# A change to a kernel

A Trainium2 kernel in raw Bass. Each change is traced through the code before it is run; then its result is given, and at the end why.

## The inputs

From the reference program:

~~~python
D_MODEL = 2048
BATCH = 1
SEQ = 512
DEPTH = 1
DEC_BATCH = 1
DEC_SEQ = 32
PAST_LEN = 256
CHUNK = 64
N_META = 16
MIX_WIDTH = D_MODEL
HEAD_DIM = 128
ATTN_WIDTH = MIX_WIDTH // 2
CONV_WIDTH = MIX_WIDTH - ATTN_WIDTH
N_HEADS = ATTN_WIDTH // HEAD_DIM
CONV_GROUP = 128
CONV_K = 3
D_FF = ((8 * D_MODEL // 3 + 255) // 256) * 256
IN_WIDTH = 3 * ATTN_WIDTH + 3 * CONV_WIDTH
SPLITS = [ATTN_WIDTH, 2 * ATTN_WIDTH, 3 * ATTN_WIDTH, 3 * ATTN_WIDTH + CONV_WIDTH, 3 * ATTN_WIDTH + 2 * CONV_WIDTH]
Q_BLOCK = 128
EPS = 1e-6
SB_SCALE = HEAD_DIM ** -0.5
kernel_name = "hymba_stickbreak_shortconv_stream_step"
_drawn_inputs = setup_inputs
def setup_inputs(seed: int = 0) -> dict:
    key = jax.random.key(seed)
    ks = jax.random.split(key, 20)
    f32 = jnp.float32
    def nrm(k, shape, scale):
        return jax.random.normal(k, shape, f32) * scale
    def gain(k, shape):
        return 1.0 + 0.05 * jax.random.normal(k, shape, f32)
    return {
        "x_prompt": nrm(ks[0], (BATCH, SEQ, D_MODEL), 1.0),
        "x_sample": nrm(ks[1], (DEC_BATCH, DEC_SEQ, D_MODEL), 1.0),
        "cache_k": nrm(ks[2], (DEPTH, DEC_BATCH, PAST_LEN, N_HEADS, HEAD_DIM), 1.0),
        "cache_v": nrm(ks[3], (DEPTH, DEC_BATCH, PAST_LEN, N_HEADS, HEAD_DIM), 1.0),
        "state_conv": nrm(ks[4], (DEPTH, DEC_BATCH, CONV_K - 1, CONV_WIDTH), 1.0),
        "meta": nrm(ks[5], (N_META, D_MODEL), 1.0),
        "w_in": nrm(ks[6], (DEPTH, D_MODEL, IN_WIDTH), D_MODEL ** -0.5),
        "w_out": nrm(ks[7], (DEPTH, MIX_WIDTH, D_MODEL), MIX_WIDTH ** -0.5),
        "conv_w": nrm(ks[8], (DEPTH, CONV_K, CONV_WIDTH), CONV_K ** -0.5),
        "g_pre_mix": gain(ks[9], (DEPTH, D_MODEL)),
        "g_post_mix": gain(ks[10], (DEPTH, D_MODEL)),
        "g_attn_out": gain(ks[11], (DEPTH, ATTN_WIDTH)),
        "g_conv_out": gain(ks[12], (DEPTH, CONV_WIDTH)),
        "g_pre_ffn": gain(ks[13], (DEPTH, D_MODEL)),
        "g_post_ffn": gain(ks[14], (DEPTH, D_MODEL)),
        "w_gate": nrm(ks[15], (DEPTH, D_MODEL, D_FF), D_MODEL ** -0.5),
        "w_up": nrm(ks[16], (DEPTH, D_MODEL, D_FF), D_MODEL ** -0.5),
        "w_down": nrm(ks[17], (DEPTH, D_FF, D_MODEL), D_FF ** -0.5),
    }
def setup_inputs(seed=0):
    import zlib
    import numpy as np
    out = dict(_drawn_inputs(seed))
    spreads = {}
    factors = {}
    for name, (base, spread) in spreads.items():
        noise = np.random.default_rng([zlib.crc32(name.encode()), seed]).standard_normal(out[name].shape)
        drawn = base * np.exp(spread * noise) if base else spread * noise
        out[name] = __import__('jax').numpy.asarray(drawn.astype(out[name].dtype))
    for name, factor in factors.items():
        out[name] = (out[name] * factor).astype(out[name].dtype)
    return out
~~~

## The kernel

This version passes the check below. Parts that the changes do not touch are left out, as marked.

~~~python
from contextlib import ExitStack
import concourse.bass as bass
from concourse import mybir
F32 = mybir.dt.float32
F32R = mybir.dt.float32r
ALU = mybir.AluOpType
ACT = mybir.ActivationFunctionType
P = 128
EPS = 1e-6
def build_layer(nc, x_prompt, x_sample, cache_k, cache_v, state_conv, meta, w_in, w_out, conv_w,
                g_pre_mix, g_post_mix, g_attn_out, g_conv_out, g_pre_ffn, g_post_ffn,
                w_gate, w_up, w_down,
# ... lines 13 to 16 left out
    NMETA = meta.shape[0]
    TP = NMETA + SEQ
    TS = x_sample.shape[1]
    T = TP + TS
# ... lines 21 to 25 left out
    GROUPS = conv_w.shape[2] // P
    PAST = cache_k.shape[2]
    DFF = w_gate.shape[2]
# ... lines 29 to 43 left out
    KH = KC // 2
    TH = (T - NMETA) // 2
    TL = 2 * TH
    FF = DFF // P
    STEPS = FF
    RING_T = 4
    B11, B21, T2, T3, T1, T4, B22 = range(7)
    A11, A12, S2, S3, S1, A22, S4 = range(7)
    KBS = [4, 4, 4, 4, 3, 3]
    NQ = KC // 4
    DSTEPS = NQ * len(KBS)
    ALL = STEPS + DSTEPS
    XD = 12
    assert 2 * sum(KBS) == FF and KH == 8 and TL == T - NMETA and max(KBS) == 4
# ... lines 58 to 61 left out
    ZW = B3 + queries_of[3]
# ... lines 63 to 73 left out
    with ExitStack() as ctx:
        slab = ctx.enter_context(nc.sbuf_tensor("slab", [P, 212736 // 4], F32))
        slab_at = nc.sbuf_base - 212736
        def sb_at(name, at, shape, dt=F32):
            return nc.alloc_sbuf_tensor_at(name, shape, dt, offset=slab_at + at)
        def sem(name):
            return ctx.enter_context(nc.semaphore(name))
        act_hi = sb_at("act_hi", 0, [P, KC, T], F32R)
        act_lo = sb_at("act_lo", 35840, [P, KC, T], F32R)
        wide = sb_at("wide", 137216, [P, KC * T])
        wide_c = wide[:, :].rearrange("p (c t) -> p c t", c=KC)
        misc = sb_at("misc", 173056, [P, KC * T])
        resid = misc[:, :].rearrange("p (c t) -> p c t", c=KC)
        RAW = 2 * TK * P
        w_raw = sb_at("w_raw", 104448, [P, RAW + T - NMETA])
        w_hi = sb_at("w_hi", 71680, [P, SLOTS, TK * P], F32R)
        w_lo = sb_at("w_lo", 88064, [P, SLOTS, TK * P], F32R)
        rstd = sb_at("rstd", 208896, [P, T])
        buf_g = sb_at("buf_g", 114816, [P, T])
        buf_e = sb_at("buf_e", 117056, [P, T])
        ff_hi = sb_at("ff_hi", 119296, [P, 4, T], F32R)
        ff_lo = sb_at("ff_lo", 128256, [P, 4, T], F32R)
        ident = sb_at("ident", 211136, [P, P])
        neg1_r = sb_at("neg1", 211648, [P, P], F32R)
        neg1 = neg1_r[:, :].bitcast(F32)
        cols = sb_at("cols", 212160, [P, NCOL])
        eps = sb_at("eps", 212640, [P, 1])
        sq_sums = sb_at("sq_sums", 212672, [P, 2, QB + 1])
        def carve(at, n):
            return misc[:, at:at + n], at + n
        at = 0
        qT, at = carve(at, 564)
        kT, at = carve(at, 564)
        vT, at = carve(at, 564)
        vtok_f, at = carve(at, 2 * 6 * P)
        ktok_f, at = carve(at, 6 * P)
        soft, at = carve(at, ZW)
        relu, at = carve(at, ZW)
        kc_tok_f, at = carve(at, 2 * P)
        kcT, at = carve(at, 2 * P)
        vc_f, at = carve(at, 2 * P)
        uext, at = carve(at, TP + TS + 4)
        ulast_f, at = carve(at, 4 * GROUPS)
        assert at <= KC * T
        vtok = vtok_f.rearrange("p (b j d) -> p b j d", b=2, j=6)
        ktok = ktok_f.rearrange("p (j d) -> p j d", j=6)
        kc_tok = kc_tok_f.rearrange("p (j d) -> p j d", j=2)
        vc = vc_f.rearrange("p (j d) -> p j d", j=2)
        ulast = ulast_f.rearrange("p (a g) -> p a g", a=4)
        xs = sb_at("xs", 0, [P, 7, 2, KH, TH], F32R)
        second_panel = sb_at("second_panel", 104448, [P, KH, 2 * P])
# ... lines 125 to 135 stand in the diff
        hid_lo = sb_at("hid_lo", 193792, [P, 7, TH], F32R)
        hid_hi = sb_at("hid_hi", 201408, [P, 7, TH], F32R)
        HID_OF = {A11: 1, A12: 2, S2: 5, S3: 0, S1: 4, A22: 3, S4: 6}
        xd = sb_at("xd", 0, [P, XD, 2, max(KBS), TH], F32R)
        y_parts = [sb_at("y_left", 104448, [P, KH, TL]), sb_at("y_right", 189440, [P, KH, TL])]
        h2_back = sb_at("h2_back", 52224, [P, KC, TL])
        y_tok = sb_at("y_tok", 0, [P, 4, QB + 1, P])
        y_sq = [sb_at(f"y_sq{j}", 87040 + j * TL * 4, [P, TL]) for j in range(2)]
        y_sq_sum = sb_at("y_sq_sum", 87040 + 2 * TL * 4, [P, TL])
        def y_of(c):
            return y_parts[c // KH][:, c % KH, :]
        ff_scr = [nc.dram_tensor(f"ff_{part}_scr", (P, 7, FF // 2, TH), F32, kind="Internal").ap()
                  for part in ("hi", "lo")]
        sp_hi, sp_lo = (ff[:, :, :].rearrange("p f t -> p (f t)")[:, 0:ZW] for ff in (ff_hi, ff_lo))
# ... lines 150 to 169 left out
        x_loaded = [[sem(f"x_loaded{j}_{h}") for h in range(3)] for j in range(QB + 1)]
# ... lines 171 to 252 left out
        product_done = sem("product_done")
        m1_copied = sem("m1_copied")
        u2_copied = sem("u2_copied")
        m7_copied = sem("m7_copied")
        c11_made = sem("c11_made")
        c22_made = sem("c22_made")
        c21_made = sem("c21_made")
        silu_made = sem("silu_made")
        c12_up = sem("c12_up")
        hid_made = sem("hid_made")
# ... lines 263 to 265 left out
        hid_stored = sem("hid_stored")
        xd_loaded = [sem(f"xd_loaded{j}") for j in range(XD)]
# ... lines 268 to 276 left out
        def tile_no(phase, k):
            per, r, first = phase
            return r * per + first + k
        def known(x):
            return isinstance(x, int)
        def loads_of(phase, k):
            per, r, first = phase
            return r * (per // 2) + (first + k) // 2 + 1
        def tile_used(phase, k):
            per, r, first = phase
            sem_of = (first_used, chunk_done)[k % 2]
            return sem_of, r * (per // 2) + (first + k) // 2 + 1
# ... lines 289 to 308 left out
        def multiply(slot, nk, width, col, x_hi, x_lo, x_at, out, ks, first, last):
# ... lines 310 to 313 left out
            for k in ks:
                for w, x, begins, ends in ((hi, x_hi, first and k == 0, False), (hi, x_lo, False, False),
# ... lines 316 to 325 left out
        LAST = STEPS - 1
        first_pair = [sum(KBS[:b]) for b in range(len(KBS) + 1)]
# ... lines 328 to 335 left out
        def tile_shape(step):
            return (KH, P) if step < STEPS else (KBS[(step - STEPS) // NQ], 2 * P)
# ... lines 338 to 349 left out
        def raw_tile(i):
            step, q = i // 7, i % 7
            if q == T2:
                return t2_of(step)
            half, n = {B11: (0, 0), T1: (0, 0), T3: (0, 1), B21: (1, 0), T4: (1, 0), B22: (1, 1)}[q]
            return block_of_weights(step, half, n)
        def tile_of(ring, i):
            return in_tile(ring[:, i % RING_T, :], i // 7)
        def step_bank(step, letter):
            return ps[:, 4 * (step % 2) + "acb".index(letter), 0:TH]
        def quarter(buf, t, n):
            return buf[:, ((1, 2), (0, 3))[t][n], :]
        def down_banks(d, q):
            pair = {"a": 3 * (d % 2), "c": 1, "b": 2}["acababa"[q]]
            return ps[:, 2 * pair:2 * pair + 2, 0:TH]
# ... lines 365 to 367 left out
        def _(sp):
            xp = x_prompt[0]
            def load_x(h):
                f = slice(x_parts[h] * P, x_parts[h + 1] * P)
                sp.dma_start(x_tok[0][0:NMETA, f], meta[:, f]).then_inc(x_loaded[0][h], 16)
                sp.dma_start(x_tok[0][NMETA:P, f], xp[0:P - NMETA, f]).then_inc(x_loaded[0][h], 16)
                for j in range(1, QB):
                    sp.dma_start(x_tok[j][:, f], xp[j * P - NMETA:(j + 1) * P - NMETA, f])\
                      .then_inc(x_loaded[j][h], 16)
                sp.dma_start(x_tok[QB][0:TAIL, f], xp[SEQ - TAIL:SEQ, f]).then_inc(x_loaded[QB][h], 16)
                sp.dma_start(x_tok[QB][TAIL:TAIL + TS, f], x_sample[0][:, f]).then_inc(x_loaded[QB][h], 16)
            def load(phase, k, src):
                t = tile_no(phase, k)
                if not known(t) or t >= 2:
                    sp.wait_ge(lo_ready, t - 1)
                dst = raw_slot(k).rearrange("p (k n) -> p k n", k=src.shape[-2])
                sp.dma_start(dst, src).then_inc(w_loaded[k % 2], 16)
# ... lines 385 to 404 left out
            for j in range(QB + 1):
                sp.wait_ge(x_loaded[j][2], 32 if j in (0, QB) else 16)
            for c in range(KC):
                if c in (8, 12):
                    load_first(c // 4)
                sp.wait_ge(h_left, c + 1)
                sp.wait_ge(h_right, c + 1)
                sp.dma_start(h_scr[:, c, :], h_ring[:, c % RING, :]).then_inc(h_stored[c % RING], 16)
# ... lines 413 to 425 left out
            sp.wait_ge(mixed, HEADS + GROUPS)
            sp.wait_ge(conv_stored, 32)
            sp.wait_ge(k_stored, 48 * HEADS)
            for j in range(2):
                sp.wait_ge(v_stored[j], 48 * HEADS // 2)
            for j in range(RING):
                sp.wait_ge(h_stored[j], 16 * (KC // RING))
            sp.dma_start(resid, h_scr).then_inc(h_loaded, 16)
            for q in range(2, KC // 2):
                load_out(q)
            def load_panel(step, half):
                _, loaded, _ = panel_of(step, half)
                if step < STEPS:
                    src = gate_up[step % 2][:, KH * half:KH * (half + 1), step // 2 * 2 * P:(step // 2 + 1) * 2 * P]
                else:
                    b, m = (step - STEPS) // NQ, (step - STEPS) % NQ
                    src = w_down_v[:, half, first_pair[b]:first_pair[b + 1], 4 * P * m:4 * P * (m + 1)]
                sp.dma_start(panel_view(step, half), src).then_inc(loaded, 16)
            sp.wait_ge(n1_ready, HEADS + GROUPS)
            load_panel(0, 0)
            sp.wait_ge(lo_ready, T_FF)
            load_panel(0, 1)
            for g in range(KC // 2):
                sp.wait_ge(h2_made, g + 1)
                sp.dma_start(h_scr[:, 2 * g:2 * g + 2, LATE], resid[:, 2 * g:2 * g + 2, LATE])                  .then_inc(h2_stored, 16)
            def store_hidden(j):
# ... lines 452 to 474 stand in the diff
                if step > 2:
                    sp.wait_ge(tile_lo, 7 * (step - 1))
# ... lines 477 to 498 stand in the diff
            for c in range(KC):
                s, f = c % 4, slice(c * P, (c + 1) * P)
                sp.wait_ge(y_copied, c + 1)
                sp.dma_start(y_prompt[0][:, f].rearrange("(j p) n -> p j n", p=P), y_tok[:, s, 0:QB, :])\
                  .then_inc(y_stored[s], 16)
                sp.dma_start(y_sample[0][:, f], y_tok[0:TS, s, QB, :]).then_inc(y_stored[s], 16)
            for s in range(4):
                sp.wait_ge(y_stored[s], 32 * (KC // 4))
        @block.tensor
        def _(pe):
            acts = (act_hi, act_lo)
            halves_of_tile = (list(range(TK // 2)), list(range(TK // 2, TK)))
            def chunk(phase, k, no, points, late=False):
                if not known(no) or no >= 2:
                    pe.wait_ge(chunk_copied, no - 1)
                out = (acc_late if late or phase[0] != PAIR_T else acc)[(k // 2) % 2]
                for half in range(2):
                    pe.wait_ge(lo_ready, tile_no(phase, k + half) + 1)
                    for part in range(2):
                        mm = multiply((k + half) % SLOTS, TK, P, 0, *acts, TK * half, out,
                                      halves_of_tile[part], half == 0, half == 1)
                        if part == 0:
# ... lines 521 to 561 left out
            def row_sums(added_up, made, total, square):
                pe.wait_ge(added_up, KC - 1)
                for part, x in enumerate((total, square)):
                    if part:
                        pe.wait_ge(made, KC)
                    for h, bank in enumerate((bank_a, bank_b)):
                        mm = nc.tensor.matmul(bank[:, 0:LHALF], neg1[:, :], x[:, h * LHALF:(h + 1) * LHALF],
                                              start=part == 0, stop=part == 1)
# ... lines 570 to 657 left out
            def walk(p, u, i, at_point, late, begin=0):
                for c in range(begin, 3):
                    points = [at_point.get(4 * c + m, lambda: None) for m in range(1, 5)]
# ... lines 661 to 690 left out
            def group(p, u, i, first_pair=False):
                last = HEADS - 1
                if first_pair and u == 0:
# ... lines 694 to 699 left out
                else:
                    at_point = {6: lambda: norm_main(i - 1, n2_log, i - 1), 8: lambda: norm_ends(i - 1)}
                    if first_pair:
# ... lines 703 to 710 left out
            for u in range(2):
                group(HEADS // 2, u, HEADS + u, first_pair=True)
# ... lines 713 to 744 left out
            for g in range(KC // 2):
                pe.wait_ge(h2_squared, g + 1)
                for c in (2 * g, 2 * g + 1):
                    for h, bank in enumerate((bank_a, bank_b)):
                        if c == 0:
                            pe.wait_ge(ms_log, 2)
                        mm = nc.tensor.matmul(bank[:, 0:TH], neg1[:, :], h2_sq[:, c, h * TH:(h + 1) * TH],
                                              start=c == 0, stop=c == KC - 1)
            mm.then_inc(ms_ready, 1)
            def product(out, i, x, begins, ends):
                hi, lo = tile_of(t_hi, i), tile_of(t_lo, i)
                for k in range(KH):
                    if i == A11 and k == KH // 2:
                        pe.wait_ge(xs_lo, 2)
                    for w, part in ((hi, 0), (hi, 1), (lo, 0)):
                        mm = nc.tensor.matmul(out, w[:, k, :], xs[:, x, part, k, :],
                                              start=begins and k == 0 and w is hi and part == 0,
                                              stop=k == KH - 1 and w is lo, skip_group_check=True)
                mm.then_inc(product_done, 1)
            xs_needed = {A11: 1, A12: 3, S2: 5, S3: 6, S1: 7, A22: 4, S4: 8}
            for step in range(STEPS):
                j = step // 2
                for q in range(7):
# ... lines 768 to 771 left out
                    if q == B11 and step >= 2:
                        pe.wait_ge(*((silu_made, 4 * j), (c12_up, j))[step % 2])
                    if q == B21 and step >= 2:
                        pe.wait_ge(c11_made, step - 1)
                    if q == T2:
                        pe.wait_ge(m1_copied, step + 1)
                    if q == T3 and step >= 2:
                        pe.wait_ge(c21_made, step - 1)
                    if q == T1:
                        pe.wait_ge(u2_copied, step + 1)
                    if q == T4:
                        pe.wait_ge(m7_copied, step + 1)
                    if q == B22:
                        pe.wait_ge(c22_made, step + 1)
                    product(step_bank(step, "acababa"[q]), i, q, q in (B11, B21, T3), True)
            for d in range(DSTEPS):
                b, m = d // NQ, d % NQ
                for q in range(7):
# ... lines 790 to 792 left out
                    if m == 0:
                        pe.wait_ge(xd_loaded[slot], 32 * ((7 * b + q) // XD + 1))
                    if d == 0:
                        if q == B11:
                            pe.wait_ge(silu_made, 4 * (STEPS // 2))
                        if q == B21:
                            pe.wait_ge(c21_made, STEPS - 1)
                        if q == T3:
                            pe.wait_ge(c12_up, STEPS // 2)
                            pe.wait_ge(c11_made, STEPS)
                    if d == 1 and q == B11:
                        pe.wait_ge(c21_made, STEPS)
# ... lines 805 to 816 left out
                    mm.then_inc(product_done, 1)
# ... lines 818 to 829 left out
        def _(act):
            A = nc.scalar.activation
# ... lines 832 to 847 left out
            def make_rstd(r):
                act.wait_ge(ms_ready, r + 1)
                out = rstd[:, LATE if r else slice(0, T)]
                if r:
                    A(out.rearrange("p (h t) -> p h t", h=2), ps[:, 4:6, 0:LHALF], ACT.Ln,
                      scale=-1.0 / D, bias=eps[:, 0:1]).then_inc(ms_log, 1)
                else:
                    A(out[:, 0:MAIN], bank_a[:, 0:MAIN], ACT.Ln, scale=-1.0 / D, bias=eps[:, 0:1])
                    A(out[:, MAIN:T], bank_b[:, 0:T - MAIN], ACT.Ln, scale=-1.0 / D, bias=eps[:, 0:1])\
                        .then_inc(ms_log, 1)
                act.wait_ge(ms_log, r + 1)
                A(out, out, ACT.Exp, scale=-0.5).then_inc(rstd_ready, 1)
            def load_log_table(r):
                A(sq_sums[:, 1, r:r + 1], eps[:, 0:1], ACT.Ln)
            def norm_log_main(n):
                act.wait_ge(n1_ready, n + 1)
                A(buf_e[:, NMETA:TP], bank_d, ACT.Ln, scale=-1.0 / P, bias=eps[:, 0:1])\
                    .then_inc(n1_log, 1)
            def norm_finish(n, bank=bank_d):
                act.wait_ge(n2_ready, n + 1)
                A(buf_e[:, TP:T], bank[:, 256:256 + TS], ACT.Ln, scale=-1.0 / P, bias=eps[:, 0:1])\
                    .then_inc(n2_log, 1)
                act.wait_ge(n2_log, n + 1)
                A(buf_e[:, LATE], buf_e[:, LATE], ACT.Exp, scale=-0.5).then_inc(norm_ready, 1)
            parts = ((bank_a, 0, 512), (bank_b, 512, 512), (bank_c, B2, ZW - B2))
            def soft_begin(a):
                act.wait_ge(z_ready, a + 1)
                for bank, at_z, n in parts:
                    A(soft[:, at_z:at_z + n], bank[:, 0:n], ACT.Abs)
                for bank, at_z, n in parts:
                    last = A(relu[:, at_z:at_z + n], bank[:, 0:n], ACT.Relu)
                last.then_inc(abs_ready, 1)
            def soft_finish(a):
                act.wait_ge(abs_ready, a + 1)
                A(soft, soft, ACT.Exp, scale=-1.0).then_inc(exp_ready, 1)
                act.wait_ge(exp_ready, a + 1)
                A(soft, soft, ACT.Ln, bias=1.0).then_inc(log_ready, 1)
            def softplus_high(a):
                act.wait_ge(sp_ready, a + 1)
                A(sp_hi, relu, ACT.Copy).then_inc(sp_hi_ready, 1)
            def weights_of(a):
                act.wait_ge(e_ready, a + 1)
                for bank, at_z, n in parts:
                    last = A(soft[:, at_z:at_z + n], bank[:, 0:n], ACT.Exp)
                last.then_inc(w_made, 1)
            def square_mix(src, n, ready):
# ... lines 894 to 896 left out
                A(buf_e[:, LATE], src[:, LATE], ACT.Square).then_inc(sq_ready, 1)
                act.wait_ge(sq_ready, n + 1)
                A(sq_hi, buf_e[:, NMETA:TP], ACT.Copy).then_inc(sq_hi_ready, 1)
            def square_row(src, out, made, added_up, c):
# ... lines 901 to 904 left out
                A(out, src, ACT.Square).then_inc(made, 1)
# ... lines 906 to 911 left out
            def square_x(h, j):
                n = P if j < QB else TAIL + TS
                k = (QB + 1) * h + j
                for part in ((0, 1), (2,))[h]:
                    act.wait_ge(x_loaded[j][part], 32 if j in (0, QB) else 16)
                if k >= 2:
                    act.wait_ge(x_squared, k - 1)
                A(squares_out[0:n, k % 2, :],
# ... lines 920 to 922 left out
            A(rstd[:, 0:1], eps[:, 0:1], ACT.Copy)
            def copy_right(c):
# ... lines 925 to 928 left out
                A(h_ring[:, c % RING, 3 * P:T], ps[:, 3 + 2 * (c % 3), 0:T - 3 * P], ACT.Copy)\
# ... lines 930 to 932 left out
            for c in range(KC):
# ... lines 934 to 940 left out
                A(act_hi[:, c, :], h_ring[:, s, :], ACT.Copy, scale=cols[:, C_PREMIX + c:C_PREMIX + c + 1])\
# ... lines 942 to 983 left out
            def group(p, u, i, first_pair=False):
                last = HEADS - 1
                for s in range(6):
                    if s == 1 and first_pair and u == 0:
# ... lines 988 to 990 left out
                    if first_pair and u == 0:
# ... lines 992 to 1004 left out
                    if first_pair and s == 0:
                        norm_log_main(last)
                    if s == 1:
                        if first_pair:
# ... lines 1009 to 1019 left out
            for u in range(2):
                group(HEADS // 2, u, HEADS + u, first_pair=True)
# ... lines 1022 to 1063 left out
            for g in range(KC // 2):
                act.wait_ge(h2_made, g + 1)
                A(h2_sq[:, 2 * g:2 * g + 2, :], resid[:, 2 * g:2 * g + 2, LATE], ACT.Square).then_inc(h2_squared, 1)
            load_log_table(2)
            def tile_high(i):
                step, q = i // 7, i % 7
                if i >= RING_T:
                    act.wait_ge(product_done, i - RING_T + 1)
                if q in (B11, B21):
                    act.wait_ge(*panel_of(step, q)[1:])
                elif q != B22:
                    act.wait_ge(t_made, 4 * step + {T1: 1, T2: 2, T3: 3, T4: 4}[q])
                nc.scalar.copy(tile_of(t_hi, i), raw_tile(i)).then_inc(tile_hi, 1)
            def x_block(c0, n, t):
                return resid[:, c0:c0 + n, NMETA + t * TH:NMETA + (t + 1) * TH]
            def x_high(x, c0, t, *ready, k=0, n=KH):
                act.wait_ge(*ready)
                nc.scalar.copy(xs[:, x, 0, k:k + n, :], x_block(c0 + k, n, t)).then_inc(xs_hi, 1)
            tile_high(B11)
            make_rstd(2)
            x_high(A11, 0, 0, x_normed, 1, n=KH // 2)
            tile_high(B21)
            x_high(A11, 0, 0, x_normed, 2, k=KH // 2, n=KH // 2)
            x_high(A12, KH, 0, x_normed, 4)
            x_high(A22, KH, 1, x_normed, 4)
            tile_high(T2)
            x_high(S2, 0, 0, s_made, 3)
            def silu(block, ready):
                act.wait_ge(*ready)
                A(block, block, ACT.Silu).then_inc(silu_made, 1)
            def finish_gate(step, j):
# ... lines 1095 to 1110 stand in the diff
                    finish_gate(step - 1, j)
                ahead = 7 * (step + 1)
# ... lines 1113 to 1132 stand in the diff
                    silu(quarter(gate, 1, 1), (c22_made, step + 1))
                tile_high(ahead + 2)
            def square_chunks(d, n):
                for c in (4 * (d % NQ) + 2 * n, 4 * (d % NQ) + 2 * n + 1):
                    if c == KC - 1:
                        load_log_table(3)
                    act.wait_ge(y_added, 7 * d + 6 + n)
                    square_row(y_of(c), y_sq[c % 2][:, :], y_squared, y_sq_added, c)
            for d in range(DSTEPS):
                i = 7 * (STEPS + d)
# ... lines 1143 to 1150 stand in the diff
                square_chunks(DSTEPS - 1, n)
            make_rstd(3)
            for c in range(KC):
                s = c % 4
                act.wait_ge(y_turned, c + 1)
                if c >= 4:
                    act.wait_ge(y_stored[s], 32 * (c // 4))
                A(y_tok[:, s, 0:3, :], ps[:, 2 * s, 0:3 * P].rearrange("p (j f) -> p j f", f=P), ACT.Copy)
                A(y_tok[:, s, 3, :], ps[:, 2 * s + 1, 0:P], ACT.Copy)
                A(y_tok[0:TS, s, QB, :], ps[0:TS, 2 * s + 1, P:2 * P], ACT.Copy)\
                    .then_inc(y_copied, 1)
        @block.vector
        def _(dve):
            V = nc.vector
# ... lines 1165 to 1168 left out
            def copy_chunk(no, par, out, scale=None):
                dve.wait_ge(chunk_done, no + 1)
                if out is qT:
                    ins = V.scalar_tensor_tensor(out=in_halves(out[:, LATE]), in0=acc_late[par],
                                                 scalar=1.0 if scale is None else scale,
                                                 in1=in_halves(rstd[:, LATE]), op0=ALU.mult, op1=ALU.mult)
                else:
                    ins = V.tensor_tensor(in_halves(out[:, 0:T]), acc[par], in_halves(rstd[:, :]), ALU.mult)
                ins.then_inc(chunk_copied, 1)
            def mix(n, src, at_col):
                dve.wait_ge(norm_ready, n + 1)
                out = wide_c[:, bass.ds(n, 1), LATE].rearrange("p c t -> p (c t)")
                V.scalar_tensor_tensor(out=out, in0=src[:, LATE], scalar=column(at_col), in1=buf_e[:, LATE],
                                       op0=ALU.mult, op1=ALU.mult).then_inc(mixed, 1)
# ... lines 1183 to 1192 left out
            def softplus(a):
                dve.wait_ge(log_ready, a + 1)
                V.tensor_tensor(relu, relu, soft, ALU.add).then_inc(sp_made, 1)
# ... lines 1196 to 1202 left out
            def conv(g):
                dve.wait_ge(u_ends, g + 1)
                taps = [column(g + C_CONVW + GROUPS * j) for j in range(3)]
                for j in range(3):
                    if j:
                        dve.wait_ge(conv_step, 4 * g + j)
                    for to, n, at_u in ((0, TP, 0), (TP, TS, TP + 2)):
                        x = uext[:, at_u + j:at_u + j + n]
                        if j == 0:
                            last = V.tensor_scalar(vT[:, to:to + n], x, taps[0], None, ALU.mult)
                        else:
                            last = V.scalar_tensor_tensor(out=vT[:, to:to + n], in0=x, scalar=taps[j],
                                                          in1=vT[:, to:to + n], op0=ALU.mult, op1=ALU.add)
                    last.then_inc(conv_step, 1)
                dve.wait_ge(conv_step, 4 * g + 3)
                V.tensor_tensor(vT[:, LATE], vT[:, LATE], qT[:, LATE], ALU.mult).then_inc(conv_step, 1)
            def conv_input(no, par, g):
                dve.wait_ge(chunk_done, no + 1)
                dve.wait_ge(c_scaled, g + 1)
                V.tensor_tensor(uext[:, 2:2 + HALF], acc[par][:, 0, :], kT[:, 0:HALF], ALU.mult)
                V.tensor_tensor(uext[:, 2 + HALF:2 + TP], acc[par][:, 1, 0:TP - HALF], kT[:, HALF:TP],
                                ALU.mult)
                V.tensor_tensor(uext[:, 4 + TP:4 + T], acc[par][:, 1, TP - HALF:HALF], kT[:, TP:T],
                                ALU.mult).then_inc(chunk_copied, 1)
# ... lines 1227 to 1245 left out
            for c in range(KC):
# ... lines 1247 to 1250 left out
                V.scalar_tensor_tensor(out=act_lo[:, c, :], in0=h_ring[:, s, :], scalar=column(C_PREMIX + c),
                                       in1=act_hi[:, c, :].bitcast(F32), op0=ALU.mult,
# ... lines 1253 to 1256 left out
            def diagonals():
                dve.wait_ge(x_squared, 2 * (QB + 1))
                V.tensor_tensor(sq_sums[:, 0, :], sq_sums[:, 0, :], sq_sums[:, 1, :], ALU.add)\
                    .then_inc(x_summed, 1)
                dve.wait_ge(x_summed, 1)
                for j in range(QB + 1):
                    n = P if j < QB else TAIL + TS
                    ins = V.tensor_scalar(buf_e[0:n, j * P:j * P + n], ident[0:n, 0:n],
                                          sq_sums[0:n, 0, j:j + 1], None, ALU.mult)
# ... lines 1266 to 1309 left out
            def group(p, u, i, first_pair=False):
                last, g, no = HEADS - 1, i - HEADS, 3 * i
                begins = first_pair and u == 0
                for s in range(6):
# ... lines 1314 to 1323 left out
                    if s == 1:
# ... lines 1325 to 1330 left out
                        elif first_pair:
                            mix(last, buf_g[:, :], C_ATTN + last)
                    if s == 3:
                        copy_chunk(no + 1, (3 * u + 1) % 2, kT)
                        dve.wait_ge(chunk_copied, no + 2)
                        V.tensor_tensor(kT[:, 0:T], kT[:, 0:T], rstd[:, :], ALU.mult).then_inc(c_scaled, 1)
# ... lines 1337 to 1350 left out
            for u in range(2):
                group(HEADS // 2, u, HEADS + u, first_pair=True)
# ... lines 1353 to 1370 left out
            def out_round(q, k_from, last=False):
                for k in range(4):
                    if k >= k_from and not (last and k + LEAD >= 4):
                        rest_of_weights((4, q, T_OUT), k + LEAD)
                    if k % 2:
# ... lines 1376 to 1378 left out
                        V.tensor_scalar(in_halves(out), acc_late[k // 2], column(c + C_POSTMIX), None,
                                        ALU.mult).then_inc(chunk_copied, 1)
# ... lines 1381 to 1386 left out
            for g in range(-1, KC // 2):
                if g + 1 < KC // 2:
                    mix_out = wide_c[:, 2 * g + 2:2 * g + 4, LATE]
                    V.tensor_tensor(mix_out, mix_out, rstd[:, LATE].unsqueeze(1).broadcast_to([P, 2, TL]), ALU.mult)                        .then_inc(scaled, 1)
                if g >= 0:
                    dve.wait_ge(scaled, g + 1)
                    h = resid[:, 2 * g:2 * g + 2, LATE]
                    V.tensor_tensor(h, h, wide_c[:, 2 * g:2 * g + 2, LATE], ALU.add).then_inc(h2_made, 1)
            def tile_rest(i):
                dve.wait_ge(tile_hi, i + 1)
                V.tensor_tensor(tile_of(t_lo, i), raw_tile(i), tile_of(t_hi, i).bitcast(F32), ALU.subtract)\
                    .then_inc(tile_lo, 1)
            def combine(step, q):
# ... lines 1400 to 1402 left out
                if q == T2:
# ... lines 1404 to 1407 left out
                out, x, y = {T1: (b11, b12, b11), T2: (t2, b22, b11), T3: (b12, b22, b12), T4: (b21, b21, t2)}[q]
                V.tensor_tensor(out, x, y, ALU.subtract).then_inc(t_made, 1)
            def x_block(c0, t, k=0, n=KH):
                return resid[:, c0 + k:c0 + k + n, NMETA + t * TH:NMETA + (t + 1) * TH]
            def x_rest(x, made, block, k=0, n=KH):
                dve.wait_ge(xs_hi, made)
                V.tensor_tensor(xs[:, x, 1, k:k + n, :], block, xs[:, x, 0, k:k + n, :].bitcast(F32), ALU.subtract)                    .then_inc(xs_lo, 1)
            def normalize(c0):
                for c in range(c0, c0 + 4):
                    last = V.scalar_tensor_tensor(out=resid[:, c, LATE], in0=resid[:, c, LATE],
                                                  scalar=column(c + C_PREFFN), in1=rstd[:, LATE],
                                                  op0=ALU.mult, op1=ALU.mult)
                last.then_inc(x_normed, 1)
            a11, a21 = (x_block(0, t) for t in range(2))
            a12, a22 = (x_block(KH, t) for t in range(2))
            tile_rest(B11)
            combine(0, T1)
            combine(0, T2)
            combine(0, T3)
            dve.wait_ge(rstd_ready, 3)
            dve.wait_ge(h2_stored, 16 * (KC // 2))
            normalize(0)
            x_rest(A11, 1, x_block(0, 0, 0, KH // 2), n=KH // 2)
            normalize(4)
            x_rest(A11, 2, x_block(0, 0, KH // 2, KH // 2), k=KH // 2, n=KH // 2)
            normalize(8)
            normalize(12)
            tile_rest(B21)
            x_rest(A12, 3, a12)
            x_rest(A22, 4, a22)
            V.tensor_tensor(a22, a21, a22, ALU.add).then_inc(s_made, 1)
            V.tensor_tensor(a21, a11, a21, ALU.subtract).then_inc(s_made, 1)
            dve.wait_ge(s_made, 1)
# ... lines 1441 to 1479 stand in the diff
            def hidden_rest(j):
                dve.wait_ge(hid_rounded, j + 1)
                V.tensor_tensor(hid_lo[:, :, :], hid[:, :, :], hid_hi[:, :, :].bitcast(F32), ALU.subtract)\
                    .then_inc(hid_split, 1)
            for step in range(STEPS):
                after_up = step % 2 == 0 and step > 0
                ahead = 7 * (step + 1)
                tile_rest(7 * step + 3)
                combine(step, T4)
                if after_up:
                    times_gate(step - 1)
# ... lines 1491 to 1498 stand in the diff
                    times_gate_rest(step - 1)
                tile_rest(7 * step + 5)
# ... lines 1501 to 1517 stand in the diff
                combine(step + 1, T2)
                tile_rest(ahead + 1)
                c21(step)
                combine(step + 1, T3)
                tile_rest(ahead + 2)
            def take_down(d, q):
                t, n, before = {B11: (0, 0, None), B21: (0, 0, B11), T2: (1, 0, None), T3: (1, 1, None),
                                T1: (1, 1, T3), T4: (1, 0, T2), B22: (0, 1, None)}[q]
                c = 4 * (d % NQ) + 2 * n
                y = y_parts[c // KH][:, c % KH:c % KH + 2, t * TH:(t + 1) * TH]
                dve.wait_ge(product_done, 7 * (STEPS + d) + q + 1)
                if d == KH // 4 and q == B11:
                    dve.wait_ge(hid_stored, 32 * (FF // 2))
                if before is not None:
                    dve.wait_ge(y_added, 7 * d + before + 1)
                elif d >= NQ:
                    dve.wait_ge(y_added, 7 * (d - NQ) + 7)
                if before is None and d < NQ:
                    V.tensor_copy(y, down_banks(d, q)).then_inc(y_added, 1)
                else:
                    V.tensor_tensor(y, down_banks(d, q), y, ALU.add).then_inc(y_added, 1)
            for d in range(DSTEPS):
                step = STEPS + d
                ahead = 7 * (step + 1)
                more = step + 1 < ALL
                if d:
                    take_down(d - 1, B22)
                tile_rest(7 * step + 3)
                combine(step, T4)
# ... lines 1547 to 1553 stand in the diff
                    times_gate_rest(LAST)
                take_down(d, B21)
# ... lines 1556 to 1563 stand in the diff
                    combine(step + 1, T1)
                take_down(d, T1)
                if more:
                    combine(step + 1, T2)
                    tile_rest(ahead + 1)
                take_down(d, T4)
                if more:
                    combine(step + 1, T3)
                    tile_rest(ahead + 2)
            take_down(DSTEPS - 1, B22)
            one_over_rms = rstd[:, LATE]
            def add_to_stream(c):
                dve.wait_ge(y_scaled, c + 1)
                V.tensor_tensor(h2_back[:, c, :], h2_back[:, c, :], y_of(c), ALU.add).then_inc(y_ready[0], 1)
            dve.wait_ge(h2_back_loaded, 16)
            dve.wait_ge(rstd_ready, 4)
            for c in range(-1, KC):
                if c + 1 < KC:
                    V.scalar_tensor_tensor(out=y_of(c + 1), in0=y_of(c + 1),
                                           scalar=column(c + 1 + C_POSTFFN), in1=one_over_rms,
                                           op0=ALU.mult, op1=ALU.mult).then_inc(y_scaled, 1)
                if c >= 0 and y_adder(c) == 0:
                    add_to_stream(c)
        def add_square(pool, total, square, made, added_up, c):
            pool.wait_ge(made, c + 1)
            if c == 0:
                ins = nc.gpsimd.tensor_copy(total, square)
            else:
                pool.wait_ge(added_up, c)
                ins = nc.gpsimd.tensor_tensor(total, total, square, ALU.add)
            ins.then_inc(added_up, 1)
        @block.gpsimd
        def _(pool):
# ... lines 1597 to 1608 left out
            def mask(buf, made, ready, heads):
                pool.wait_ge(x_squared, 2 * (QB + 1))
                pool.wait_ge(made, heads)
                for at_z, n, first in ((0, P, NMETA), (B1, P, 0), (B3, P, 0), (B2, P, 0), (BTT, TAIL, 0),
                                       (BNN, TS, 0)):
                    x = buf[0:n, at_z:at_z + n]
                    last = G.affine_select(out=x, in_=x, compare_op=ALU.is_gt, fill=0.0, base=first,
# ... lines 1616 to 1629 left out
            for c in range(KC):
                if y_adder(c) == 1:
                    pool.wait_ge(y_scaled, c + 1)
                    G.tensor_tensor(h2_back[:, c, :], h2_back[:, c, :], y_of(c), ALU.add).then_inc(y_ready[1], 1)
# ... lines 1634 to 1636 left out
def kernel(**inputs):
# ... lines 1638 to 1645 left out
    _, seq, d = inputs["x_prompt"].shape
    _, ts, _ = inputs["x_sample"].shape
    tp = inputs["meta"].shape[0] + seq
    depth, _, _, heads, hd = inputs["cache_k"].shape
# ... lines 1650 to 1658 left out
~~~

## The check

Each version is built for the chip and then run in the instruction-level simulator with its race detector on. The run must end, and the outputs must be finite and agree with the reference within bounds. A version can fail by a data race, a semaphore race, a deadlock, NaN or inf, wrong values, a read of memory that it has not written, or a refusal by the build. The simulator fills memory that was never written with NaN and refuses most reads of bytes that still belong to an earlier tile.

## Change 1, to the kernel above

~~~diff
--- before.py
+++ after.py
@@ -125,11 +125,10 @@
         panels = [sb_at("panel0", 121856, [P, KH, 2 * P]), sb_at("panel1", 173056, [P, KH, 2 * P]),
                   sb_at("panel2", 181248, [P, KH, 2 * P])]
         t2_raw = sb_at("t2_raw", 130048, [P, KH, P])
-        m1 = sb_at("m1", 134144, [P, TH])
-        u2 = sb_at("u2", 135232, [P, TH])
-        m7 = sb_at("m7", 169984, [P, TH])
-        t_hi = sb_at("t_hi", 137216, [P, RING_T, KH * P], F32R)
-        t_lo = sb_at("t_lo", 153600, [P, RING_T, KH * P], F32R)
+        m1, u2, m7 = ([sb_at(f"{name}_{odd}", (at, at_odd)[odd], [P, TH]) for odd in range(2)]
+                      for name, at, at_odd in (("m1", 134144, 171264), ("u2", 135232, 209024), ("m7", 170176, 136320)))
+        t_hi = sb_at("t_hi", 137408, [P, RING_T, KH * P], F32R)
+        t_lo = sb_at("t_lo", 153792, [P, RING_T, KH * P], F32R)
         h2_sq = sb_at("h2_sq", 35840, [P, KC, TL])
         gate = sb_at("gate", 189440, [P, 4, TH])
         hid = sb_at("hid", 193792, [P, 7, TH])
@@ -452,23 +451,6 @@
                 sp.wait_ge(hid_split, j + 1)
                 for part, src in enumerate((hid_hi, hid_lo)):
                     sp.dma_start(ff_scr[part][:, :, j, :], src[:, :, :].bitcast(F32)).then_inc(hid_stored, 16)
-            def load_hidden(i):
-                b, q = i // 7, i % 7
-                sp.wait_ge(hid_stored, 32 * first_pair[b + 1])
-                for part in range(2):
-                    sp.dma_start(xd[:, i % XD, part, 0:KBS[b], :].bitcast(F32),
-                                 ff_scr[part][:, HID_OF[q], first_pair[b]:first_pair[b + 1], :])\
-                      .then_inc(xd_loaded[i % XD], 16)
-            def load_hidden_after(step, q):
-                if step == LAST and q < 6:
-                    sp.wait_ge(product_done, 7 * step + q + 1)
-                    load_hidden(2 * q)
-                    load_hidden(2 * q + 1)
-                elif step >= STEPS and (step - STEPS) % NQ == NQ - 1:
-                    i = (step - STEPS) // NQ * 7 + q + XD
-                    if i < 7 * len(KBS):
-                        sp.wait_ge(product_done, 7 * step + q + 1)
-                        load_hidden(i)
             for step in range(1, ALL):
                 if step == 2:
                     sp.wait_ge(xs_lo, 8)
@@ -477,22 +459,13 @@
                 if step == 1:
                     sp.wait_ge(tile_lo, T1 + 1)
                 load_panel(step, 0)
-                if step >= LAST + 2:
-                    for q in range(4, 7):
-                        load_hidden_after(step - 2, q)
                 if step > 3 and step % 2 == 0 and step // 2 - 2 < FF // 2:
                     store_hidden(step // 2 - 2)
-                if step >= LAST + 1:
-                    for q in range(2):
-                        load_hidden_after(step - 1, q)
                 if step == 1:
                     sp.wait_ge(xs_lo, 8)
                 else:
                     sp.wait_ge(tile_lo, 7 * (step - 1) + T1 + 1)
                 load_panel(step, 1)
-                if step >= LAST + 1:
-                    for q in range(2, 4):
-                        load_hidden_after(step - 1, q)
                 if step == ALL - NQ + 1:
                     sp.wait_ge(product_done, 7 * (ALL - NQ))
                     sp.dma_start(h2_back[:, :, :], h_scr[:, :, LATE]).then_inc(h2_back_loaded, 16)
@@ -1095,16 +1068,41 @@
                 silu(quarter(gate, 1, 0), (c21_made, step + 1))
                 act.wait_ge(product_done, 7 * step + 7)
                 A(quarter(gate, 0, 1), step_bank(step, "a"), ACT.Silu).then_inc(silu_made, 1)
-            def copy_out(out, step, q, letter, made, free):
+            def copy_out(out, step, q, letter, made):
                 act.wait_ge(product_done, 7 * step + q + 1)
-                if step:
-                    act.wait_ge(free, step)
-                A(out[:, :], step_bank(step, letter), ACT.Copy).then_inc(made, 1)
+                if step >= 2:
+                    if step % 2:
+                        act.wait_ge(hid_made, step // 2)
+                    else:
+                        act.wait_ge({B11: c11_made, T2: c21_made, T3: c22_made}[q], step - 1)
+                A(out[step % 2][:, :], step_bank(step, letter), ACT.Copy).then_inc(made, 1)
             def round_hidden(j):
                 act.wait_ge(hid_summed, 4 * (j + 1))
                 if j:
                     act.wait_ge(hid_stored, 32 * j)
                 nc.scalar.copy(hid_hi[:, :, :], hid[:, :, :]).then_inc(hid_rounded, 1)
+            def load_hidden(i):
+                b, q = i // 7, i % 7
+                act.wait_ge(hid_stored, 32 * first_pair[b + 1])
+                for part in range(2):
+                    act.dma_start(xd[:, i % XD, part, 0:KBS[b], :].bitcast(F32),
+                                  ff_scr[part][:, HID_OF[q], first_pair[b]:first_pair[b + 1], :])\
+                        .then_inc(xd_loaded[i % XD], 16)
+            def load_hidden_after(step, q):
+                first = []
+                if step == LAST:
+                    first = {0: (0, 1), 1: (2, 3), 2: (4, 5), 3: (6,)}.get(q, ())
+                elif step == STEPS + 1 and 0 <= q < 5:
+                    first = (7 + q,)
+                for i in first:
+                    act.wait_ge(product_done, 7 * LAST + i // 2 + 1)
+                    load_hidden(i)
+                d = step - STEPS
+                if d >= 0 and d % NQ == NQ - 1 and 0 <= q < 7:
+                    i = d // NQ * 7 + q + XD
+                    if i < 7 * len(KBS):
+                        act.wait_ge(product_done, 7 * step + q + 1)
+                        load_hidden(i)
             for step in range(STEPS):
                 is_gate, j = step % 2 == 0, step // 2
                 if not is_gate:
@@ -1113,20 +1111,24 @@
                 tile_high(7 * step + 3)
                 if step == 0:
                     x_high(S3, 0, 1, s_made, 2)
-                copy_out(m1, step, B11, "a", m1_copied, c11_made)
+                copy_out(m1, step, B11, "a", m1_copied)
                 tile_high(7 * step + 4)
                 if step == 0:
                     x_high(S1, KH, 1, s_made, 1)
+                load_hidden_after(step, 0)
                 tile_high(7 * step + 5)
-                copy_out(u2, step, T2, "a", u2_copied, c21_made)
+                load_hidden_after(step, 1)
+                if not is_gate and j:
+                    round_hidden(j - 1)
+                copy_out(u2, step, T2, "a", u2_copied)
                 tile_high(7 * step + 6)
+                load_hidden_after(step, 2)
                 if step == 0:
                     act.wait_ge(tile_lo, B22 + 1)
                     x_high(S4, KH, 0, s_made, 4)
-                copy_out(m7, step, T3, "b", m7_copied, c22_made)
-                if is_gate and step:
-                    round_hidden(j - 1)
+                copy_out(m7, step, T3, "b", m7_copied)
                 tile_high(ahead)
+                load_hidden_after(step, 3)
                 tile_high(ahead + 1)
                 if is_gate:
                     silu(quarter(gate, 0, 0), (c11_made, step + 1))
@@ -1143,8 +1145,9 @@
                 for q in range(3, 10):
                     if i + q < 7 * ALL:
                         tile_high(i + q)
-                    if d == 0 and q == 6:
+                    if d == 1 and q == 4:
                         round_hidden(FF // 2 - 1)
+                    load_hidden_after(STEPS + d, q - 4)
                     if d > DSTEPS - NQ and q in (4, 6):
                         square_chunks(d - 1, q // 2 - 2)
             for n in range(2):
@@ -1441,39 +1444,44 @@
             V.tensor_tensor(a11, a22, a11, ALU.subtract).then_inc(s_made, 1)
             tile_rest(T2)
             x_rest(S2, 5, a11)
-            def quarters(step):
-                return hid if step % 2 else gate
+            def sum_of(step, up, t, n):
+                return up[1][:, :] if step % 2 else quarter(gate, t, n)
             def c11(step):
                 dve.wait_ge(product_done, 7 * step + B21 + 1)
                 dve.wait_ge(m1_copied, step + 1)
                 if step >= 2 and step % 2 == 0:
                     dve.wait_ge(hid_made, step // 2)
-                if step >= 3 and step % 2:
-                    dve.wait_ge(hid_stored, 32 * (step // 2))
-                V.tensor_tensor(quarter(quarters(step), 0, 0), step_bank(step, "c"), m1[:, :], ALU.add)\
+                V.tensor_tensor(sum_of(step, m1, 0, 0), step_bank(step, "c"), m1[step % 2][:, :], ALU.add)\
                     .then_inc(c11_made, 1)
             def c22(step):
                 dve.wait_ge(product_done, 7 * step + T1 + 1)
                 dve.wait_ge(m7_copied, step + 1)
-                V.tensor_tensor(quarter(quarters(step), 1, 1), step_bank(step, "a"), m7[:, :], ALU.add)                    .then_inc(c22_made, 1)
+                V.tensor_tensor(sum_of(step, m7, 1, 1), step_bank(step, "a"), m7[step % 2][:, :], ALU.add)\
+                    .then_inc(c22_made, 1)
             def c21(step):
                 dve.wait_ge(product_done, 7 * step + T4 + 1)
                 dve.wait_ge(u2_copied, step + 1)
-                V.tensor_tensor(quarter(quarters(step), 1, 0), step_bank(step, "b"), u2[:, :], ALU.add)                    .then_inc(c21_made, 1)
+                V.tensor_tensor(sum_of(step, u2, 1, 0), step_bank(step, "b"), u2[step % 2][:, :], ALU.add)\
+                    .then_inc(c21_made, 1)
             def times_gate(step):
                 dve.wait_ge(product_done, 7 * step + B22 + 1)
                 dve.wait_ge(silu_made, 4 * (step // 2 + 1))
-                V.tensor_tensor(quarter(hid, 0, 1), step_bank(step, "a"), quarter(gate, 0, 1), ALU.mult)                    .then_inc(c12_up, 1)
+                if step > 1:
+                    dve.wait_ge(hid_stored, 32 * (step // 2))
+                V.tensor_tensor(quarter(hid, 0, 1), step_bank(step, "a"), quarter(gate, 0, 1), ALU.mult)\
+                    .then_inc(c12_up, 1)
             def times_gate_rest(step):
                 dve.wait_ge(c21_made, step + 1)
-                V.tensor_tensor(hid[:, 0:2, :], hid[:, 0:2, :], gate[:, 0:2, :], ALU.mult)
-                V.tensor_tensor(hid[:, 3, :], hid[:, 3, :], gate[:, 3, :], ALU.mult).then_inc(hid_made, 1)
+                V.tensor_tensor(quarter(hid, 0, 0), m1[1][:, :], quarter(gate, 0, 0), ALU.mult)
+                V.tensor_tensor(quarter(hid, 1, 1), m7[1][:, :], quarter(gate, 1, 1), ALU.mult)
+                V.tensor_tensor(quarter(hid, 1, 0), u2[1][:, :], quarter(gate, 1, 0), ALU.mult).then_inc(hid_made, 1)
+            d21, d11, d12, d22, s1, s2, s4 = (hid[:, h, :] for h in range(7))
             def hidden_sums(j):
-                d21, d11, d12, d22, s1, s2, s4 = (hid[:, h, :] for h in range(7))
                 dve.wait_ge(hid_made, j + 1)
                 V.tensor_tensor(s1, d21, d22, ALU.add).then_inc(hid_summed, 1)
                 dve.wait_ge(hid_summed, 4 * j + 1)
                 V.tensor_tensor(d21, d11, d21, ALU.subtract).then_inc(hid_summed, 1)
+            def more_hidden_sums(j):
                 V.tensor_tensor(s2, s1, d11, ALU.subtract).then_inc(hid_summed, 1)
                 dve.wait_ge(hid_summed, 4 * j + 3)
                 V.tensor_tensor(s4, d12, s2, ALU.subtract).then_inc(hid_summed, 1)
@@ -1491,8 +1499,10 @@
                 if step == 0:
                     x_rest(S3, 6, a21)
                 if step % 2 and step > 1:
-                    hidden_rest(step // 2 - 1)
+                    hidden_sums(step // 2 - 1)
                 tile_rest(7 * step + 4)
+                if step % 2 and step > 1:
+                    more_hidden_sums(step // 2 - 1)
                 if step == 0:
                     x_rest(S1, 7, a22)
                 if after_up:
@@ -1501,17 +1511,15 @@
                 if step == 0:
                     dve.wait_ge(s_made, 3)
                     V.tensor_tensor(a12, a12, a11, ALU.subtract).then_inc(s_made, 1)
-                elif step % 2 == 0:
+                else:
                     c11(step)
+                if step % 2 and step > 1:
+                    hidden_rest(step // 2 - 1)
                 tile_rest(7 * step + 6)
                 if step == 0:
                     x_rest(S4, 8, a12)
                     dve.wait_ge(xs_lo, 8)
                     c11(step)
-                if step % 2:
-                    c11(step)
-                if after_up:
-                    hidden_sums(step // 2 - 1)
                 tile_rest(ahead)
                 combine(step + 1, T1)
                 c22(step)
@@ -1547,7 +1555,8 @@
                 if d == 0:
                     times_gate(LAST)
                 if d == 1:
-                    hidden_rest(FF // 2 - 1)
+                    hidden_sums(FF // 2 - 1)
+                    more_hidden_sums(FF // 2 - 1)
                 take_down(d, B11)
                 tile_rest(7 * step + 4)
                 if d == 0:
@@ -1556,8 +1565,8 @@
                 tile_rest(7 * step + 5)
                 take_down(d, T2)
                 tile_rest(7 * step + 6)
-                if d == 0:
-                    hidden_sums(FF // 2 - 1)
+                if d == 1:
+                    hidden_rest(FF // 2 - 1)
                 take_down(d, T3)
                 if more:
                     tile_rest(ahead)
~~~

### Trace

1. The hunks, in order.
- Layout: m1, u2, m7 become pairs by step parity; t_hi, t_lo and m7 move up 192 bytes.
- SP: load_hidden and load_hidden_after go, with their waits on hid_stored and product_done.
- SP loop: the three calls go.
- ACT: copy_out writes out[step % 2] with new waits; the xd loads now issue from ACT.
- ACT gate/up loop: round_hidden(j-1) moves to odd steps; load calls at q = 0..3.
- ACT down loop: round_hidden(21) at d=1, q=4; load calls with q-4.
- DVE: odd-step sums go in place into m1[1], m7[1], u2[1]; the hid_stored wait moves from c11 to times_gate; hidden_sums is split.
- DVE gate/up loop (two hunks): hidden_sums, more_hidden_sums, hidden_rest move to odd steps; c11 moves earlier.
- DVE down loop (two hunks): the same three move to d=1.

2. Sizes. T=560, TH=272, so [P, TH] is 1088 bytes; KC=16, STEPS=44, LAST=43, NQ=4, first_pair = 0,4,8,12,16,19,22. Byte ranges:
- m1[0] 134144–135232, u2[0] –136320, m7[1] –137408.
- t_hi 137408–153792, t_lo –170176, m7[0] –171264, m1[1] –172352, below panel1 at 173056.
- u2[1] 209024–210112, inside rstd (208896–211136); rstd[:, LATE] starts at 208960.
The chain has no overlap; the rstd alias remains.

3. Does u2[1] spoil rstd? The first write is ACT's copy_out(u2, 1). The last readers are DVE's normalize calls, and ACT earlier runs `x_high(A12, KH, 0, x_normed, 4)`, which waits for all four. make_rstd(3) rewrites LATE whole after ms_ready 4. The last u2[1] reader is times_gate_rest(43), which increments hid_made; hidden_sums(21), round_hidden(21) on ACT and then make_rstd(3) follow it by waits. Closed.
t_lo and m7[0] overlap `wide` (137216–173056); m1[1] lies in its last chunk, whose reader increments h2_made; ACT waits `h2_made, g + 1` for all g before tile_high. Closed.

4. copy_out on even steps. m1[0] at step s was read by c11(s-2), whose count is s-1: the wait is `c11_made, step - 1`. The same holds for u2/c21 and m7/c22. On odd steps the last reader is times_gate_rest(s-2), count (s-1)/2 = step // 2: step 3 waits hid_made 1, step 43 waits 21. times_gate_rest(1) runs in DVE step 2, so this is met. Its increment sits on the last of three DVE instructions, as before. It waits `c21_made, step + 1`; c21 follows c11 and c22 in the strict-FIFO vector queue. Closed.

5. Writers of hid. Now only times_gate (slot 2), times_gate_rest (slots 1, 3, 0) and the sums write it. times_gate(s) waits `hid_stored, 32 * (step // 2)`: for s=3, 32, the store of pair 0, which follows hid_split 1, so hidden_rest(0) has read hid and the DMA has read hid_lo, whose bytes (193792) are hid's. times_gate_rest follows it on DVE. Is it reachable? DVE step 4 runs times_gate(3); hidden_rest(0) ran in step 3. SP's store_hidden(0) stands at step 4, behind `tile_lo, 7 * (step - 1)` = 21, made at the end of DVE step 2. Reachable; the panel waits ahead of load_panel precede it unchanged.

6. Splitting the sums. s2 reads s1, which hidden_sums already waited for with `hid_summed, 4 * j + 1`. Counts stay four per pair. In step 3 ACT's round_hidden(0) comes after tile_high(26) and waits hid_summed 4. DVE gives it after tile_rest(25), needing only tile_hi 26. DVE's hidden_rest(0) waits hid_rounded 1 after tile_rest(26) and c11(3), whose m1_copied 4 ACT issued earlier. No cycle. round_hidden(j) waits hid_stored 32j: for j=1 in step 5, store 0, already issued at SP step 4.

7. First xd loads, step 43 on ACT. load(0..6) wait hid_stored 128, long met, and product_done 301 + i//2 + 1. xs slot x spans 17408 bytes, xd slot 8704, so xd slot i lies in xs slot i//2, last read by product 301 + i//2. The wait matches. Reachability: i=6 needs product 304 (count 305), placed after tile_high(308), which itself waits 308-4+1 = 305. i=0,1 wait 302 after tile_high(305), also 302; i=2,3 wait 303; i=4,5 wait 304. Each equals the wait of the preceding tile_high, so no new blocking arises.

8. Loads 7..11 at d=1, loop q=4..8. They belong to b=1: hid_stored 256, product_done at most 307. First use is d=4, `xd_loaded[slot], 32`. Issued in time.

9. Reloads. At d%4==3, i = 7b + q + 12, slot (7b+q)%12, the slot just read by product q of step d, waited as `7 * step + q + 1`. With loop index q' = q+4, q' runs 4..9, so q runs 0..5 only; q'=3 gives -1 and is refused by `0 <= q < 7`. q=6 would need q'=10, outside `range(3, 10)`. At the next d, d%4==0, so nothing picks it up. The removed SP code covered it with `for q in range(4, 7): load_hidden_after(step - 2, q)`.

10. Which loads are issued. d=3: i=12..17, not 18. d=7: 19..24, not 25. d=11: 26..31, not 32. d=15: 33..38, not 39. d=19: 40, 41. The diff header shows `for q in range(3, 10)` as context, and the only call in that loop is `load_hidden_after(STEPS + d, q - 4)`. The two lines before it (`for d`, `i = ...`) are printed, and the hunk continues to `for n in range(2)`, so no other call exists.

11. Following i=18: b=2, q=4 (T1), slot 6. At d=8, m=0, PE waits `xd_loaded[slot], 32 * ((7 * b + q) // XD + 1)` = 32·2 = 64. The line defining slot is left out; the count formula and the index i % XD of the loads fix it as 6. xd_loaded[6] has 32 from i=6. The next increment is i=30, issued at d=11 after product_done of step 55, which needs PE past d=8. PE stops at product 4 of d=8; ACT stops on product_done in tile_high; DVE stops on product_done or tile_hi. Nothing can raise the semaphore.

12. Anything earlier? At d=1, ACT's round_hidden(21) follows tile_high(i+4) and waits hid_summed 88 and hid_stored 672 (store 20, SP step 44). DVE makes the sums after tile_rest(i+3). take_down at d==2 waits hid_stored 704; store 21 stands at SP step 46 behind tile_lo 315 and hid_split 22, made in DVE d=1, which needs tiles up to 321, whose panels (step 45, 46 half 0) load before the store. Reachable. Loads at d=3 need hid_stored 384 or less. DMA issue from ACT is a legal HWDGE queue per the Trainium skill, "DMA: Bandwidth & Descriptors". xd_loaded keeps two DMAs per wait with the full 32 demanded.

13. Weighing. The aliasing of u2[1] and the reordered sums close on printed waits. The missing loads 18, 25, 32, 39 are certain on every schedule, and the first leaves PE waiting for xd_loaded[6] to reach 64 at d=8. A race report on the moved hid accesses is the only thing that could come first, and none was found. The run is expected to hang.

Verdict before the run: it deadlocks (chance of passing: 3 in 100).

### Result

The version deadlocked.

~~~text
DeadlockException: Deadlock detected!
simulate(): machine quiescent with 6 timeline(s) still parked — deadlock:
  Core 0: PE waits for ACT, ACT waits for PE.
  Core 0: PE is stuck at I-17626 (EventSemaphore, just before kernel.py:787): xd_loaded6 (Sem229) is 32 and must be >= 64. ACT I-23175 (DMACopy, kernel.py:1088) would add 16, but comes 54 instructions after I-23095, where ACT is stuck; 1 more instruction would add to it.
  Core 0: ACT is stuck at I-23095 (EventSemaphore, just before kernel.py:1049): product_done (Sem209) is 368 and must be >= 369. PE I-17650 (Matmult, kernel.py:787) would add 1, but comes 24 instructions after I-17626, where PE is stuck; 107 more instructions would add to it.
  Core 0: DVE is stuck at I-26598 (EventSemaphore, just before kernel.py:1546): product_done (Sem209) is 368 and must be >= 369. PE I-17650 (Matmult, kernel.py:787) would add 1, but comes 24 instructions after I-17626, where PE is stuck; 107 more instructions would add to it.
  Core 0: SP is stuck at I-739 (DMACopy, kernel.py:442): tile_lo (Sem208) is 372 and must be >= 376. DVE I-26604 (TensorTensor, kernel.py:1400) would add 1, but comes 4 instructions after I-26598, where DVE is stuck; 103 more instructions would add to it.
  Core 0: PL is stuck at I-27466 (TensorCopy, kernel.py:1599): y_squared (Sem237) is 0 and must be >= 1. ACT I-23403 (Activation, kernel.py:878) would add 1, but comes 206 instructions after I-23095, where ACT is stuck; 15 more instructions would add to it.
~~~

## Trying a fix

Steps 9 to 11 found it: xd_loaded6 stays 32 below the 64 PE needs at d=8, because load 18 is never issued. ACT waits for product_done 369. Loads 25, 32 and 39 share the slip; the loop's unused q=3 pass can issue all four.

~~~diff
--- before.py
+++ after.py
@@ -1148,5 +1148,5 @@
                     if d == 1 and q == 4:
                         round_hidden(FF // 2 - 1)
-                    load_hidden_after(STEPS + d, q - 4)
+                    load_hidden_after(STEPS + d - (q < 4), (q - 4) % 7)
                     if d > DSTEPS - NQ and q in (4, 6):
                         square_chunks(d - 1, q // 2 - 2)
~~~

The q=3 pass now handles product 6 of the previous down step, after a tile_high that already waits for that product. Loads 18, 25, 32 and 39 therefore issue before ACT makes the tile for product 4, their first use. At d=0 to 3 the extra call issues nothing. Counts return to 32 per slot use, with no new storage. A race beyond d=8 that the hang hid is the remaining risk. Chance of passing: 90 in 100.

The patched version passed the check.

The run ends clean, so the race detector found no race beyond d=8 either; a chip was not tried. The patch cures the fault: the four missing loads are issued, with their own waits, and the loads stay on ACT. It gives up nothing of the change. "the loop's unused q=3 pass" is too broad: that pass already ran `tile_high(i + q)`, and only its load call did nothing. The printed code shows no further place to mend.

## Why change 1 failed

PE waits `xd_loaded[slot], 32 * ((7 * b + q) // XD + 1)`, so every block from 0 to 41 must be loaded, at two DMAs of 16 each. The rule comes from this line. Before the change, SP's `for q in range(4, 7)` with `load_hidden_after(step - 2, q)` reached product 6 of every down step that has a reload.

A chip would hang too (not run): the Trainium skill, "Debugging Trainium Hangs", names unsatisfiable semaphore waits as a cause.

The trace in hindsight. Steps 9 to 11 decided it and hold.

Step 1 errs in having `hidden_rest` move to odd steps and to d=1: it stood there before, and the change only puts it later in the same step. In step 4, "the last of three DVE instructions, as before" is right only about the last: the earlier `times_gate_rest` had two instructions. Neither touches a conclusion.

Step 5 is false in "made at the end of DVE step 2": tile_lo 21 comes from tile_rest(20), and tile_rest(21), (22) and (23) follow in that step. The conclusion stands. Step 12 errs in counting half 0 of step 46 among the panels of the tiles up to 321: tile 321 is 7·45+6, the last of step 45, and step 46 begins at tile 322. Its conclusion stands too.

Step 11 took `slot` from a left-out line; the message confirms 6. Its open "product_done or tile_hi" for DVE is product_done 369. Step 3 rested on the left-out definition of LATE, step 12 on the left-out panel_of.

The patched version keeps the u2[1] alias and the moved hid accesses, so in the simulator they raise no fault. The trace named no second fault.

To carry over. When calls that issue DMAs move into a loop with a shifted index, list the argument values the new loop reaches, ends included, and match them against every semaphore count the consumer waits for.
